# A change to a kernel

A Trainium2 kernel in Tile. Each change is traced through the code before it is run; then its result is given, and at the end why.

## The inputs

From the reference program:

~~~python
D_MODEL = 2048
BATCH = 1
SEQ = 256
DEPTH = 1
GRID_W = 64
HEAD_DIM = 128
N_Q_HEADS = 16
N_KV_HEADS = 4
Q_BLOCK = 128
ROPE_THETA = 10000.0
ROPE_AXIS_DIM = HEAD_DIM // 2
HGRN_HEADS = D_MODEL // 128
HGRN_EXPAND = 128
HGRN_HEAD_V = D_MODEL // HGRN_HEADS
HGRN_CHUNK = 64
D_FF = 4 * D_MODEL
PLE_DIM = 256
EPS = 1e-6
ATTN_Q = N_Q_HEADS * HEAD_DIM
ATTN_KV = N_KV_HEADS * HEAD_DIM
HGRN_K = HGRN_HEADS * HGRN_EXPAND
HGRN_V = HGRN_HEADS * HGRN_HEAD_V
IN_SPLITS = (ATTN_Q, ATTN_KV, ATTN_KV, HGRN_K, HGRN_K, HGRN_K, HGRN_V, HGRN_V, D_MODEL, D_MODEL)
D_IN = ATTN_Q + 2 * ATTN_KV + 3 * HGRN_K + 2 * HGRN_V + 2 * D_MODEL
kernel_name = "hybrid_gqa_axialrope_hgrn2_bidir_gated_merge"
_drawn_inputs = setup_inputs
def setup_inputs(seed: int = 0) -> dict:
    key = jax.random.key(seed)
    ks = jax.random.split(key, 20)
    f32 = jnp.float32
    nrm = lambda k, shape, scale: jax.random.normal(k, shape, f32) * scale
    gain = lambda k, shape: 1.0 + 0.05 * jax.random.normal(k, shape, f32)
    return {
        "x": jax.random.normal(ks[0], (BATCH, SEQ, D_MODEL), f32),
        "p": jax.random.normal(ks[1], (DEPTH, BATCH, SEQ, PLE_DIM), f32),
        "g_mix": gain(ks[2], (DEPTH, D_MODEL)),
        "w_in": nrm(ks[3], (DEPTH, D_MODEL, D_IN), D_MODEL ** -0.5),
        "g_q": gain(ks[4], (DEPTH, HEAD_DIM)),
        "g_k": gain(ks[5], (DEPTH, HEAD_DIM)),
        "w_o_attn": nrm(ks[6], (DEPTH, ATTN_Q, D_MODEL), ATTN_Q ** -0.5),
        "hgrn_lb": nrm(ks[7], (DEPTH + 1, 2, HGRN_K), 0.5),
        "g_hgrn": gain(ks[8], (DEPTH, HGRN_HEAD_V)),
        "w_o_hgrn": nrm(ks[9], (DEPTH, HGRN_V, D_MODEL), HGRN_V ** -0.5),
        "w_out": nrm(ks[10], (DEPTH, D_MODEL, D_MODEL), D_MODEL ** -0.5),
        "g_mlp": gain(ks[11], (DEPTH, D_MODEL)),
        "w_up": nrm(ks[12], (DEPTH, D_MODEL, D_FF), D_MODEL ** -0.5),
        "w_down": nrm(ks[13], (DEPTH, D_FF, D_MODEL), D_FF ** -0.5),
        "g_ple": gain(ks[14], (DEPTH, D_MODEL)),
        "w_ple_gate": nrm(ks[15], (DEPTH, D_MODEL, D_MODEL), D_MODEL ** -0.5),
        "w_ple": nrm(ks[16], (DEPTH, PLE_DIM, D_MODEL), PLE_DIM ** -0.5),
        "g_final": gain(ks[17], (D_MODEL,)),
    }
def setup_inputs(seed=0):
    import zlib
    import numpy as np
    out = dict(_drawn_inputs(seed))
    spreads = {}
    factors = {'g_q': 8.0, 'g_k': 8.0, 'hgrn_lb': 3.826, 'g_hgrn': 3.318, 'g_ple': 26.018}
    for name, (base, spread) in spreads.items():
        noise = np.random.default_rng([zlib.crc32(name.encode()), seed]).standard_normal(out[name].shape)
        drawn = base * np.exp(spread * noise) if base else spread * noise
        out[name] = __import__('jax').numpy.asarray(drawn.astype(out[name].dtype))
    for name, factor in factors.items():
        out[name] = (out[name] * factor).astype(out[name].dtype)
    return out
~~~

## The kernel

This version passes the check below.

~~~python
import numpy as np
import concourse.bass as bass
from concourse import mybir
F32 = mybir.dt.float32
F32R = mybir.dt.float32r
U8 = mybir.dt.uint8
AF = mybir.ActivationFunctionType
ALU = mybir.AluOpType
AX = mybir.AxisListType
PSUM = bass.MemoryType.PSUM
P = 128
D = 2048
S = 256
KT = D // P
NT = S // P
HD = 128
EPS = 1e-6
GROUPS = ["k", "v", "q0", "q1", "q2", "q3"] + [f"{c}{j}" for c in "igab" for j in range(4)]
LEVELS = (1, 2, 4, 8, 16, 32, 64)
MOV_AHEAD = 2
PREP_AHEAD = 1
def build(tc, xT, xtok, pT, gains, gfin_in, ropet, ident_in, masks_in, ghg_in, lb_in,
          w_mov, w_st, w_oa, w_oh, w_out, w_up, w_dn, w_pg, w_ple, out):
    nc = tc.nc
    act, dve, pool, pe, sp = nc.scalar, nc.vector, nc.gpsimd, nc.tensor, nc.sync
    def view(t, off, dims):
        return bass.AP(t.tensor, t.offset + off, [list(t.ap[0])] + [list(d) for d in dims])
    MLP = ("u0", "u1", "d0", "u2", "d1", "u3", "d2", "d3")
    order = []
    def plan(arr, n, j):
        order.extend((arr, j, c) for c in range(n))
    for g in GROUPS[:6]:
        plan("in", 4, GROUPS.index(g))
    for j in range(4):
        for g in "ig":
            plan("in", 4, GROUPS.index(f"{g}{j}"))
        for h in range(4 * j, 4 * j + 4):
            order.extend(("st", 3 * h + a) for a in range(3))
    for j in range(4):
        plan("in", 4, GROUPS.index(f"a{j}"))
        plan("oa", 4, j)
        plan("in", 4, GROUPS.index(f"b{j}"))
        plan("oh", 4, j)
    for j in range(4):
        plan("out", 4, j)
    for step in MLP:
        c = int(step[1])
        if step[0] == "u":
            order.extend(("up", 16 * c + f) for f in range(16))
        else:
            for j in range(4):
                plan("dn", 4, 4 * c + j)
    order += [("ple", 0), ("ple", 1)]
    for j in range(4):
        plan("pg", 4, j)
    aps = {"in": w_mov, "st": w_st, "oa": w_oa, "oh": w_oh, "out": w_out, "up": w_up, "dn": w_dn, "pg": w_pg,
           "ple": w_ple}
    import contextlib
    with contextlib.ExitStack() as es:
        def open_pool(name, bufs=1, **kw):
            st = contextlib.ExitStack()
            p = st.enter_context(tc.tile_pool(name=name, bufs=bufs, **kw))
            return p, st
        cst, st_ = open_pool("cst"); es.enter_context(st_)
        wraw, st_ = open_pool("wraw"); es.enter_context(st_)
        com, st_ = open_pool("com"); es.enter_context(st_)
        big, st_ = open_pool("big", 6); es.enter_context(st_)
        psg, st_ = open_pool("psg", 4, space=PSUM); es.enter_context(st_)
        psm, st_ = open_pool("psm", 4, space=PSUM); es.enter_context(st_)
        cnt = [0]
        def nm(s):
            cnt[0] += 1
            return f"{s}_{cnt[0]}"
        def bigt(dt, shape):
            return big.tile(shape, dt, tag="big", name=nm("big"))
        def gps():
            return psg.tile([P, 512], F32, tag="g", name=nm("g"))
        def mps():
            return psm.tile([P, 512], F32, tag="m", name=nm("m"))
        raws, preps = {}, {}
        pos = [0, 0, 0]
        def load(i):
            key = order[i]
            r = wraw.tile([P, 2048], F32, tag="raw", bufs=3, name=nm("raw"))
            src = aps[key[0]][key[1:]]
            if i == 0:
                sp.dma_start(r[:, :1024], src[:, :1024])
                sp.dma_start(r[:, 1024:], src[:, 1024:])
            else:
                sp.dma_start(r, src)
            raws[i] = r
        def prep(i):
            r = raws.pop(i)
            his, los = [], []
            for hf in range(2):
                sl = r[:, hf * 1024:(hf + 1) * 1024]
                hi = wraw.tile([P, 1024], F32R, tag="hi", bufs=4, name=nm("hi"))
                lo = wraw.tile([P, 1024], F32R, tag="lo", bufs=4, name=nm("lo"))
                act.activation(hi, sl, AF.Copy)
                dve.tensor_tensor(lo, sl, hi, ALU.subtract)
                his.append(hi)
                los.append(lo)
            preps[i] = (his, los)
        def next_w(key):
            i = pos[0]
            assert order[i] == key, (order[i], key)
            while pos[1] < min(len(order), i + 1 + MOV_AHEAD):
                load(pos[1]); pos[1] += 1
            while pos[2] < min(len(order), i + 1 + PREP_AHEAD):
                prep(pos[2]); pos[2] += 1
            pos[0] += 1
            return preps.pop(i)
        clock = [0.0]
        woven = []
        def weave(gen):
            woven.append([gen, 0.0])
        def advance(entry):
            try:
                entry[1] = clock[0] + next(entry[0])
            except StopIteration:
                woven.remove(entry)
        def tick(us):
            clock[0] += us
            for entry in list(woven):
                if clock[0] >= entry[1]:
                    advance(entry)
                    break
        def flush():
            while woven:
                advance(min(woven, key=lambda en: en[1]))
        def wsl(w, k, n):
            per = 1024 // n
            t = w[k // per]
            o = (k % per) * n
            return t[:, o:o + n]
        def xs(X, k):
            return X[k // 8][:, k % 8]
        def gemm_st(key, X, last=None):
            his, los = next_w(key)
            ps = gps()
            for k in range(KT):
                if k == 12 and last:
                    last()
                x = xs(X, k)
                pe.matmul(ps, wsl(his, k, P), x, start=k == 0, stop=False)
                pe.matmul(ps[:, :S], wsl(los, k, P), x[:, 0, :], start=False, stop=k == KT - 1)
                tick(0.327)
            return ps
        def merge(ps, z):
            act.activation(z, ps[:, S:], AF.Copy)
            dve.tensor_tensor(z, ps[:, :S], z, ALU.add)
            return z
        def gemm_mov(arr, j, X, last=None):
            ps = [gps() for _ in range(NT)]
            for c in range(4):
                if c == 3 and last:
                    last()
                his, los = next_w((arr, j, c))
                for a, ws in ((0, his), (1, his), (0, los)):
                    for kk in range(4):
                        k = 4 * c + kk
                        for t in range(NT):
                            pe.matmul(ps[t], xs(X, k)[:, a, t * P:(t + 1) * P], wsl(ws, kk, 512),
                                      start=k == 0 and a == 0 and ws is his, stop=k == KT - 1 and ws is los)
                        tick(0.433)
            return ps
        def proj(g, X):
            return gemm_mov("in", GROUPS.index(g), X)
        def to_T(srcs, X, e0, gain=None):
            yield 2.5
            for e in (e0, e0 + 2):
                tp = mps()
                for a in range(2):
                    for t in range(NT):
                        o = (e - e0 + a) * P
                        pe.transpose(tp[:, a * S + t * P:a * S + (t + 1) * P], srcs[t][:, o:o + P], ident)
                if gain is None:
                    dst = X[e // 8][:, e % 8:e % 8 + 2]
                    tv = tp.rearrange("p (e t) -> p e t", e=2)
                    act.activation(dst[:, :, 0, :], tv, AF.Copy)
                    dve.tensor_tensor(dst[:, :, 1, :], tv, dst[:, :, 0, :], ALU.subtract)
                else:
                    for a in range(2):
                        dst, tv, g = xs(X, e + a), tp[:, a * S:(a + 1) * S], gain[:, e + a:e + a + 1]
                        act.activation(dst[:, 0, :], tv, AF.Copy, scale=g)
                        dve.scalar_tensor_tensor(dst[:, 1, :], tv, g, dst[:, 0, :], ALU.mult, ALU.subtract)
                yield 0.5
        def ctile(shape, dt=F32):
            n = nm("c")
            return cst.tile(shape, dt, tag=n, name=n)
        ph1, st1 = open_pool("ph1", side="right")
        def t1(shape, tag, bufs=1, dt=F32):
            return ph1.tile(shape, dt, tag=tag, bufs=bufs, name=nm(tag))
        gn = ctile([P, 4, KT])
        ident = ctile([P, P])
        ones = ctile([P, 1])
        nhalf = ctile([P, 8])
        masks = ctile([P, len(LEVELS), P], U8)
        ghg = ctile([P, HD])
        lbt = ctile([P, 2, 2, KT])
        rp = t1([P, 2, 2 * NT, HD], "qT")
        mkf = t1([P, len(LEVELS), P], "pt")
        xf = bigt(F32, [P, KT, S])
        xg = bigt(F32, [P, KT, S])
        Hx = [bigt(F32R, [P, 8, 2, S]) for _ in range(2)]
        Hm = [bigt(F32R, [P, 8, 2, S]) for _ in range(2)]
        acc = t1([P, S], "acc")
        quarter = lambda X, qd: X[qd // 2][:, 4 * (qd % 2):4 * (qd % 2) + 4]
        def load_x(qd):
            sp.dma_start(xf[:, 4 * qd:4 * qd + 4], xT[:, 4 * qd:4 * qd + 4])
        def split(X, src, qd):
            hq = quarter(X, qd)
            act.activation(hq[:, :, 0, :], src, AF.Copy)
            dve.tensor_tensor(hq[:, :, 1, :], src, hq[:, :, 0, :], ALU.subtract)
        def scale_x(qd, eng):
            q4 = slice(4 * qd, 4 * qd + 4)
            eng.tensor_tensor(xg[:, q4], xf[:, q4], gn[:, 0, q4].unsqueeze(2).to_broadcast([P, 4, S]), ALU.mult)
            split(Hx, xg[:, q4], qd)
        dve.memset(ones, 1.0)
        dve.memset(nhalf, -0.5)
        sp.dma_start(gn, gains)
        load_x(0)
        load(0)
        load_x(1)
        load_x(2)
        load(1)
        load_x(3)
        pos[1] = 2
        scale_x(0, dve)
        prep(0)
        scale_x(1, dve)
        scale_x(2, pool)
        prep(1)
        scale_x(3, pool)
        pos[2] = 2
        def rsq(outt, v, n):
            pool.tensor_tensor(outt, v, nhalf[:, :n], ALU.pow)
        def token_r(acc, rt):
            ps = mps()
            for t in range(NT):
                pe.matmul(ps[:, t:t + 1], acc[:, t * P:(t + 1) * P], ones, start=True, stop=True)
            dve.tensor_scalar(rt, ps[:, :NT], 1.0 / D, EPS, ALU.mult, ALU.add)
            rsq(rt, rt, NT)
        def bcast_r(rt, R):
            ps = mps()
            for t in range(NT):
                pe.matmul(ps[:, t * P:(t + 1) * P], rt[:, t:t + 1].to_broadcast([P, P]), ident,
                          start=True, stop=True)
            dve.tensor_copy(R, ps[:, :S])
        rtok = ctile([P, NT])
        rtok_s = ctile([P, NT])
        R0 = t1([P, S], "R0")
        ropeg = t1([P, 2, 2, NT, HD], "ropeg")
        lmx = ctile([P, 2, KT])
        lex = ctile([P, 2, 2, KT])
        lsum = ctile([P, 2, KT])
        low = ctile([P, 2, KT])
        oml = ctile([P, 2, KT])
        def setup():
            for ap, src in ((ident, ident_in), (rp, ropet), (mkf, masks_in), (ghg, ghg_in), (lbt, lb_in)):
                sp.dma_start(ap, src)
            yield 5.0
            for qd in range(4):
                sq = xf[:, 4 * qd:4 * qd + 4]
                act.activation(sq, sq, AF.Square)
                pool.tensor_tensor(sq[:, 0:2], sq[:, 0:2], sq[:, 2:4], ALU.add)
                if qd == 0:
                    pool.tensor_tensor(acc, sq[:, 0], sq[:, 1], ALU.add)
                else:
                    pool.tensor_tensor(sq[:, 0], sq[:, 0], sq[:, 1], ALU.add)
                    pool.tensor_tensor(acc, acc, sq[:, 0], ALU.add)
                yield 2.0
            yield 4.0
            token_r(acc, rtok)
            dve.tensor_scalar(rtok_s, rtok, HD ** -0.5, None, ALU.mult)
            for w in (1, 0):
                for t in range(NT):
                    for a in range(2):
                        pool.tensor_tensor(ropeg[:, w, a, t], rp[:, 0, NT * a + t], rp[:, 1, 2 * w + a], ALU.mult)
            yield 8.0
            bcast_r(rtok, R0)
            dve.tensor_copy(masks, mkf)
            for qd in range(4):
                xq = xg[:, 4 * qd:4 * qd + 4]
                pool.tensor_tensor(xq, xq, R0.unsqueeze(1).to_broadcast([P, 4, S]), ALU.mult)
                split(Hm, xq, qd)
                yield 3.0
            dve.tensor_tensor(lmx, lbt[:, 0], lbt[:, 1], ALU.max)
            dve.tensor_tensor(lex, lbt, lmx.unsqueeze(1).to_broadcast([P, 2, 2, KT]), ALU.subtract)
            act.activation(lex, lex, AF.Exp)
            dve.tensor_tensor(lsum, lex[:, 0], lex[:, 1], ALU.add)
            dve.reciprocal(lsum, lsum)
            dve.tensor_tensor(low, lex[:, 0], lsum, ALU.mult)
            dve.tensor_tensor(oml, lex[:, 1], lsum, ALU.mult)
        def heads_T(ps, w, tag):
            zas = []
            for t in range(NT):
                ss = t1([P, 4], "ss", 2)
                scr = t1([P, HD], "scr", 2)
                for h in range(4):
                    act.activation(scr, ps[t][:, h * HD:(h + 1) * HD], AF.Square,
                                   scale=rtok_s[:, t:t + 1], accum_out=ss[:, h:h + 1])
                rs = t1([P, 4], "rs", 2)
                dve.tensor_scalar(rs, ss, EPS, None, ALU.add)
                rsq(rs, rs, 4)
                dve.tensor_scalar(rs, rs, rtok[:, t:t + 1], None, ALU.mult)
                zn = com.tile([P, 4, HD], F32, tag="ya", bufs=2, name=nm("zn"))
                for h in range(4):
                    act.activation(zn[:, h], ps[t][:, h * HD:(h + 1) * HD], AF.Copy, scale=rs[:, h:h + 1])
                za = t1([P, 4, HD], "za", 2)
                zb = t1([P, 4, HD], "zb", 1)
                cg = ropeg[:, w, 0, t].unsqueeze(1).to_broadcast([P, 4, HD])
                dve.tensor_tensor(za, zn, cg, ALU.mult)
                zs = view(zn, HD // 2, [[HD, 4], [-HD // 2, 2], [1, HD // 2]])
                sg = view(ropeg[:, w, 1, t], 0, [[0, 4], [HD // 2, 2], [1, HD // 2]])
                dve.tensor_tensor(zb.rearrange("p h (a b) -> p h a b", a=2), zs, sg, ALU.mult)
                dve.tensor_tensor(za, za, zb, ALU.add)
                zas.append(za)
            yield 6.0
            dstT = t1([P, 4, 2, S], tag, 1, F32R)
            for t in range(NT):
                tp = mps()
                for h in range(4):
                    pe.transpose(tp[:, h * P:(h + 1) * P], zas[t][:, h], ident)
                tv = tp.rearrange("p (h t) -> p h t", h=4)
                hi, lo = (dstT[:, :, a, t * P:(t + 1) * P] for a in range(2))
                act.activation(hi, tv, AF.Copy)
                dve.tensor_tensor(lo, tv, hi, ALU.subtract)
                yield 1.0
            return dstT
        kT = None
        def make_kT(ps):
            nonlocal kT
            kT = yield from heads_T(ps, 1, "kT")
        va = t1([P, NT, 2, 512], "va", 1, F32R)
        TERMS = ((0, 0), (1, 0), (0, 1))
        SC = HD ** -0.5
        def attend(j, ps):
            qT = yield from heads_T(ps, 0, "qT")
            probs, pts = {}, {}
            for i in range(6):
                if i < 4:
                    sc = mps()
                    for t in range(NT):
                        for n, (a, b) in enumerate(TERMS):
                            pe.matmul(sc[:, t * S:(t + 1) * S], qT[:, i, a, t * P:(t + 1) * P], kT[:, j, b],
                                      start=n == 0, stop=n == 2)
                    mx = t1([P, NT], "mx", 2)
                    dve.tensor_reduce(mx, sc.rearrange("p (t s) -> p t s", t=NT), AX.X, ALU.max)
                    dve.tensor_scalar(mx, mx, -SC, None, ALU.mult)
                    pr = com.tile([P, NT, S], F32, tag="yb", bufs=2, name=nm("pr"))
                    sm = t1([P, NT], "sm", 2)
                    for t in range(NT):
                        act.activation(pr[:, t], sc[:, t * S:(t + 1) * S], AF.Exp, bias=mx[:, t:t + 1], scale=SC,
                                       accum_out=sm[:, t:t + 1])
                    dve.reciprocal(sm, sm)
                    for t in range(NT):
                        dve.tensor_scalar(pr[:, t], pr[:, t], sm[:, t:t + 1], None, ALU.mult)
                    probs[i] = pr
                    yield 1.0
                if 0 <= i - 2 < 4:
                    pt = pts.pop(i - 2)
                    av = mps()
                    for s in range(NT):
                        for n, (a, b) in enumerate(TERMS):
                            pe.matmul(av[:, :S], va[:, s, a, j * HD:(j + 1) * HD], pt[:, s, b],
                                      start=s == n == 0, stop=s == NT - 1 and n == 2)
                    o = xs(OA, 4 * j + i - 2)
                    act.activation(o[:, 0, :], av[:, :S], AF.Copy)
                    dve.tensor_tensor(o[:, 1, :], av[:, :S], o[:, 0, :], ALU.subtract)
                    yield 1.0
                if 0 <= i - 1 < 4:
                    pr = probs.pop(i - 1)
                    tp = mps()
                    for s in range(NT):
                        for t in range(NT):
                            pe.transpose(tp[:, s * S + t * P:s * S + (t + 1) * P], pr[:, t, s * P:(s + 1) * P], ident)
                    pt = t1([P, NT, 2, S], "pt", 1, F32R)
                    tv = tp.rearrange("p (s t) -> p s t", s=NT)
                    act.activation(pt[:, :, 0], tv, AF.Copy)
                    dve.tensor_tensor(pt[:, :, 1], tv, pt[:, :, 0], ALU.subtract)
                    pts[i - 1] = pt
                yield 3.0
        weave(setup())
        ps = proj("k", Hx)
        weave(make_kT(ps))
        ps = proj("v", Hx)
        for t in range(NT):
            act.activation(va[:, t, 0], ps[t], AF.Copy, scale=rtok[:, t:t + 1])
            dve.scalar_tensor_tensor(va[:, t, 1], ps[t], rtok[:, t:t + 1], va[:, t, 0], ALU.mult, ALU.subtract)
        OA = [bigt(F32R, [P, 8, 2, S]) for _ in range(2)]
        for j in range(4):
            weave(attend(j, proj(f"q{j}", Hx)))
        ps_i0 = proj("i0", Hm)
        flush()
        st1.close()
        ph2, st2 = open_pool("ph2", side="right")
        def t2(shape, tag, bufs=2, dt=F32):
            return ph2.tile(shape, dt, tag=tag, bufs=bufs, name=nm(tag))
        OH = [bigt(F32R, [P, 8, 2, S]) for _ in range(2)]
        def scan_head(h, q, T, vi, gg):
            hh = h % 4
            KK = t2([P, 2, S], "KK")
            dve.tensor_scalar(KK, T, -1.0, 1.0, ALU.mult, ALU.add)
            KS = t2([P, S], "KS", 1)
            pool.tensor_tensor(KS, KK[:, 0], KK[:, 1], ALU.add)
            QQ = t2([P, 2, S], "QQ")
            dve.tensor_tensor(QQ, q.unsqueeze(1).to_broadcast([P, 2, S]), view(T, S, [[-S, 2], [1, S]]), ALU.mult)
            SD = t2([P, NT, P], "SD")
            tiles = lambda ap: ap[:, :S].rearrange("p (t s) -> p t s", t=NT)
            def merged(t, off, L, n):
                return view(t, off, [[2 * L, n], [S + L, 2], [1, L]])
            def keys(L):
                kc = t2([P, S], "kc")
                act.activation(kc.rearrange("p (n a b) -> p n a b", a=2, b=L), merged(KK, 0, L, S // (2 * L)), AF.Copy)
                return kc
            kc = keys(1)
            yield 4.5
            for li, L in enumerate(LEVELS):
                pl = mps()
                for t in range(NT):
                    pe.matmul(pl[:, t * P:(t + 1) * P], kc[:, t * P:(t + 1) * P], merged(QQ, t * P, L, P // (2 * L)),
                              start=True, stop=True)
                nb = S // L
                kv, qv = merged(KK, 0, L, nb // 2), merged(QQ, 0, L, nb // 2)
                dve.tensor_tensor(kv, kv, view(T, 1, [[2, nb // 2], [nb - 1, 2], [0, L]]), ALU.mult)
                if L < 64:
                    kc = keys(2 * L)
                dve.tensor_tensor(qv, qv, view(T, nb + 1, [[2, nb // 2], [-(nb + 1), 2], [0, L]]), ALU.mult)
                if li == 0:
                    act.activation(SD, tiles(pl), AF.Copy)
                else:
                    dve.copy_predicated(SD, masks[:, li].unsqueeze(1).to_broadcast([P, NT, P]), tiles(pl))
                if L < 64:
                    Tn = t2([P, 2, nb // 2], f"T{2 * L}", 1)
                    pool.tensor_tensor(Tn, view(T, 0, [[nb, 2], [2, nb // 2]]),
                                       view(T, 1, [[nb, 2], [2, nb // 2]]), ALU.mult)
                    T = Tn
                yield 3.0 if L == 1 else 2.0
            pd = mps()
            for t in range(NT):
                pe.matmul(pd[:, t * P:(t + 1) * P], KS[:, t * P:(t + 1) * P], q[:, t * P:(t + 1) * P],
                          start=True, stop=True)
            dve.copy_predicated(SD, masks[:, 0].unsqueeze(1).to_broadcast([P, NT, P]), tiles(pd))
            yield 1.0
            px = mps()
            pe.matmul(px[:, P:2 * P], KK[:, 0, 0:P], QQ[:, 1, P:2 * P], start=True, stop=True)
            pe.matmul(px[:, 0:P], KK[:, 1, P:2 * P], QQ[:, 0, 0:P], start=True, stop=True)
            SX = t2([P, NT, P], "SX", 1)
            act.activation(SX, tiles(px), AF.Copy)
            yield 1.5
            po = mps()
            for t in range(NT):
                ov = po[:, t * P:(t + 1) * P]
                pe.matmul(ov, SD[:, t], vi[:, t, hh * P:(hh + 1) * P], start=True, stop=False)
                pe.matmul(ov, SX[:, t], vi[:, 1 - t, hh * P:(hh + 1) * P], start=False, stop=True)
            ss = t2([P, NT], "ss")
            og = t2([P, NT, P], "og", 1)
            for t in range(NT):
                act.activation(og[:, t], po[:, t * P:(t + 1) * P], AF.Square, scale=HD ** -0.5,
                               accum_out=ss[:, t:t + 1])
            dve.tensor_scalar(ss, ss, EPS, None, ALU.add)
            rsq(ss, ss, NT)
            for t in range(NT):
                dve.scalar_tensor_tensor(og[:, t], po[:, t * P:(t + 1) * P], ss[:, t:t + 1],
                                         gg[:, t, hh * P:(hh + 1) * P], ALU.mult, ALU.mult)
            yield 5.0
            tp = mps()
            for t in range(NT):
                pe.transpose(tp[:, t * P:(t + 1) * P], og[:, t], ident)
            o = xs(OH, h)
            act.activation(o[:, 0, :], tp[:, :S], AF.Copy)
            dve.tensor_tensor(o[:, 1, :], tp[:, :S], o[:, 0, :], ALU.subtract)
        for j in range(4):
            ps = proj(f"i{j}", Hm) if j else ps_i0
            vi = t2([P, NT, 512], "vi")
            for t in range(NT):
                act.activation(vi[:, t], ps[t], AF.Copy)
            ps = proj(f"g{j}", Hm)
            gg = t2([P, NT, 512], "gg")
            for t in range(NT):
                act.activation(gg[:, t], ps[t], AF.Sigmoid)
                dve.tensor_tensor(gg[:, t], ps[t], gg[:, t], ALU.mult)
                g4 = gg[:, t].rearrange("p (h v) -> p h v", h=4)
                pool.tensor_tensor(g4, g4, ghg.unsqueeze(1).to_broadcast([P, 4, HD]), ALU.mult)
            for h in range(4 * j, 4 * j + 4):
                ps = gemm_st(("st", 3 * h), Hm)
                q = t2([P, S], "q")
                sg = t2([P, S], "sg")
                merge(ps, q)
                act.activation(sg, q, AF.Sigmoid)
                dve.tensor_tensor(q, q, sg, ALU.mult)
                T = t2([P, 2, S], "T1")
                for d in range(2):
                    ps = gemm_st(("st", 3 * h + 1 + d), Hm)
                    merge(ps, T[:, d])
                    act.activation(T[:, d], T[:, d], AF.Sigmoid)
                    dve.tensor_scalar(T[:, d], T[:, d], oml[:, d, h:h + 1], low[:, d, h:h + 1], ALU.mult, ALU.add)
                weave(scan_head(h, q, T, vi, gg))
        ctok = lambda tag: [com.tile([P, 512], F32, tag=tag, bufs=2, name=nm(tag)) for _ in range(NT)]
        MX = None
        for j in range(4):
            ya, yb = ctok("ya"), ctok("yb")
            ps = proj(f"a{j}", Hm)
            for t in range(NT):
                act.activation(ya[t], ps[t], AF.Sigmoid)
            ps = gemm_mov("oa", j, OA)
            for t in range(NT):
                dve.tensor_tensor(ya[t], ps[t], ya[t], ALU.mult)
            ps = proj(f"b{j}", Hm)
            for t in range(NT):
                act.activation(yb[t], ps[t], AF.Sigmoid)
            if j == 0:
                flush()
                st2.close()
                ph3, st3 = open_pool("ph3", side="right")
                MX = [ph3.tile([P, 8, 2, S], F32R, tag=f"MX{i}", name=nm("MX")) for i in range(2)]
            ps = gemm_mov("oh", j, OH)
            for t in range(NT):
                dve.tensor_tensor(yb[t], ps[t], yb[t], ALU.mult)
                dve.tensor_tensor(ya[t], ya[t], yb[t], ALU.add)
            weave(to_T(ya, MX, 4 * j))
        xr = bigt(F32, [P, NT, D])
        for t in range(NT):
            sp.dma_start(xr[:, t], xtok[t])
        H1 = [bigt(F32R, [P, 8, 2, S]) for _ in range(2)]
        rows = lambda j: [xr[:, t, 512 * j:512 * j + 512] for t in range(NT)]
        sums = [ctile([P, NT, 4]) for _ in range(3)]
        rr = [ctile([P, NT]) for _ in range(3)]
        def squares(i, j, t):
            act.activation(junk(), rows(j)[t], AF.Square, accum_out=sums[i][:, t, j:j + 1])
        def row_r(i):
            dve.tensor_reduce(rr[i], sums[i], AX.X, ALU.add)
            dve.tensor_scalar(rr[i], rr[i], 1.0 / D, EPS, ALU.mult, ALU.add)
            rsq(rr[i], rr[i], NT)
        junk = lambda: com.tile([P, 512], F32, tag="yb", bufs=2, name=nm("junk"))
        for j in range(4):
            ps = gemm_mov("out", j, MX, last=flush)
            for t in range(NT):
                dve.tensor_tensor(rows(j)[t], ps[t], rows(j)[t], ALU.add)
                squares(0, j, t)
            weave(to_T(rows(j), H1, 4 * j, gn[:, 1]))
        UA = UB = Hp = t4 = None
        r1s = ctile([P, NT])
        for step in MLP:
            c = int(step[1])
            if step[0] == "u":
                for f in range(16):
                    ps = gemm_st(("up", c * 16 + f), H1, last=flush if c == f == 0 else None)
                    if c == f == 0:
                        st3.close()
                        ph4, st4 = open_pool("ph4", side="right")
                        def t4(shape, tag, bufs=2, dt=F32):
                            return ph4.tile(shape, dt, tag=tag, bufs=bufs, name=nm(tag))
                        row_r(0)
                        dve.tensor_tensor(r1s, rr[0], rr[0], ALU.mult)
                        UA = [bigt(F32R, [P, 8, 2, S]) for _ in range(2)]
                        UB = [t4([P, 8, 2, S], f"UB{i}", 1, F32R) for i in range(2)]
                    r = merge(ps, t4([P, S], "r"))
                    uu = t4([P, S], "uu")
                    dve.scalar_tensor_tensor(uu, r, 0.0, r, ALU.max, ALU.mult)
                    u = xs(UA if c % 2 == 0 else UB, f)
                    act.activation(u[:, 0, :], uu, AF.Copy)
                    dve.tensor_tensor(u[:, 1, :], uu, u[:, 0, :], ALU.subtract)
                continue
            if c == 3:
                Hp = [bigt(F32R, [P, 8, 2, S]) for _ in range(2)]
            for j in range(4):
                ps = gemm_mov("dn", 4 * c + j, UA if c % 2 == 0 else UB)
                for t in range(NT):
                    xj = rows(j)[t]
                    dve.scalar_tensor_tensor(xj, ps[t], r1s[:, t:t + 1], xj, ALU.mult, ALU.add)
                    if c == 3:
                        squares(1, j, t)
                if c == 3:
                    weave(to_T(rows(j), Hp, 4 * j, gn[:, 2]))
        pH = bigt(F32R, [P, 2, 2, S])
        pf = com.tile([P, 2, S], F32, tag="ya", bufs=2, name=nm("pf"))
        gfin = bigt(F32, [P, D])
        sp.dma_start(pf, pT)
        sp.dma_start(gfin, gfin_in)
        act.activation(pH[:, :, 0, :], pf, AF.Copy)
        dve.tensor_tensor(pH[:, :, 1, :], pf, pH[:, :, 0, :], ALU.subtract)
        PP = bigt(F32, [P, NT, D])
        for c in range(2):
            his, los = next_w(("ple", c))
            for j in (2 * c, 2 * c + 1):
                ps = [gps() for _ in range(NT)]
                for a, ws in ((0, his), (1, his), (0, los)):
                    for k in range(2):
                        for t in range(NT):
                            pe.matmul(ps[t], pH[:, k, a, t * P:(t + 1) * P], wsl(ws, 2 * (j % 2) + k, 512),
                                      start=k == 0 and a == 0 and ws is his, stop=k == 1 and ws is los)
                        tick(0.433)
                for t in range(NT):
                    act.activation(PP[:, t, 512 * j:512 * j + 512], ps[t], AF.Copy)
        row_r(1)
        for j in range(4):
            ps = gemm_mov("pg", j, Hp, last=flush)
            for t in range(NT):
                z = com.tile([P, 512], F32, tag="ya", bufs=2, name=nm("z"))
                xj = rows(j)[t]
                act.activation(z, ps[t], AF.Sigmoid, scale=rr[1][:, t:t + 1])
                dve.tensor_tensor(z, z, PP[:, t, 512 * j:512 * j + 512], ALU.mult)
                dve.tensor_tensor(xj, xj, z, ALU.add)
                squares(2, j, t)
                if j < 3:
                    pool.tensor_tensor(xj, xj, gfin[:, 512 * j:512 * j + 512], ALU.mult)
        row_r(2)
        for j in range(4):
            for t in range(NT):
                xj, r = rows(j)[t], rr[2][:, t:t + 1]
                if j == 3:
                    dve.scalar_tensor_tensor(xj, xj, r, gfin[:, 512 * j:512 * j + 512], ALU.mult, ALU.mult)
                elif t == 0:
                    dve.tensor_scalar(xj, xj, r, None, ALU.mult)
                else:
                    act.activation(xj, xj, AF.Copy, scale=r)
                sp.dma_start(out[t][:, 512 * j:512 * j + 512], xj)
        st4.close()
def _stationary(w, n):
    return np.ascontiguousarray(w.reshape(KT, P, n, P).transpose(2, 1, 0, 3).reshape(n, P, D))
def _moving(w):
    return np.ascontiguousarray(w.reshape(4, 4, P, -1, 512).transpose(3, 0, 2, 1, 4).reshape(-1, 4, P, D))
def _feat(v):
    return np.moveaxis(v.reshape(v.shape[:-1] + (KT, P)), -1, 0)
def kernel(x, p, g_mix, w_in, g_q, g_k, w_o_attn, hgrn_lb, g_hgrn, w_o_hgrn, w_out,
           g_mlp, w_up, w_down, g_ple, w_ple_gate, w_ple, g_final):
    import concourse.bacc as bacc
    import concourse.tile as tile
    from concourse.bass_utils import run_bass_kernel_spmd
    A = lambda a: np.asarray(a)
    x, p, w_in = A(x)[0], A(p)[0, 0], A(w_in)[0]
    perm = np.concatenate([np.r_[0:32], np.r_[64:96], np.r_[32:64], np.r_[96:128]])
    o = 0
    cols = {}
    for name, n in (("q", 2048), ("k", 512), ("v", 512), ("qr", 2048), ("ff", 2048), ("fb", 2048),
                    ("i", 2048), ("g", 2048), ("ga", 2048), ("gr", 2048)):
        cols[name] = w_in[:, o:o + n]
        o += n
    def hperm(w):
        return w.reshape(D, -1, HD)[:, :, perm].reshape(D, -1)
    cols["q"], cols["k"] = hperm(cols["q"]), hperm(cols["k"])
    w_mov = np.concatenate([_moving(cols[c]) for c in ("k", "v", "q", "i", "g", "ga", "gr")])
    sq, sf, sb = (_stationary(cols[c], 16) for c in ("qr", "ff", "fb"))
    w_st = np.stack([sq, sf, sb], 1).reshape(48, P, D)
    w_dn = _moving(A(w_down)[0].reshape(4, D, D).transpose(1, 0, 2).reshape(D, 4 * D))
    w_pl = np.ascontiguousarray(A(w_ple)[0].reshape(2, P, 2, 2, 512).transpose(2, 1, 3, 0, 4).reshape(2, P, D))
    gains = np.stack([_feat(A(g)) for g in (A(g_mix)[0], A(g_mlp)[0], A(g_ple)[0], A(g_final))], 1)
    t = np.arange(S)
    inv = (10000.0 ** (-np.arange(0, 64, 2, dtype=np.float32) / 64)).astype(np.float32)
    ar = (t // 64).astype(np.float32)[:, None] * inv
    ac = (t % 64).astype(np.float32)[:, None] * inv
    ang = np.concatenate([ar, ac], 1).astype(np.float32)
    cos = np.concatenate([np.cos(ang), np.cos(ang)], 1)
    sin = np.concatenate([-np.sin(ang), np.sin(ang)], 1)
    tok = lambda a: a.reshape(NT, P, HD).transpose(1, 0, 2)
    rope = np.zeros((P, 2, 2 * NT, HD), np.float32)
    rope[:, 0, :NT], rope[:, 0, NT:] = tok(cos), tok(sin)
    for w, g in enumerate((A(g_q)[0], A(g_k)[0])):
        rope[:, 1, 2 * w] = g[perm][None]
        rope[:, 1, 2 * w + 1] = np.roll(g[perm], HD // 2)[None]
    ii = np.arange(P)
    masks = np.stack([ii[:, None] == ii[None]] +
                     [(ii[:, None] // (2 * L) == ii[None] // (2 * L)) & (ii[:, None] // L != ii[None] // L)
                      for L in LEVELS[1:]], 1).astype(np.float32)
    feed = {
        "xT": np.ascontiguousarray(x.reshape(S, KT, P).transpose(2, 1, 0)),
        "xtok": np.ascontiguousarray(x.reshape(NT, P, D)),
        "pT": np.ascontiguousarray(p.reshape(S, 2, P).transpose(2, 1, 0)),
        "gains": np.ascontiguousarray(gains),
        "gfin_in": np.ascontiguousarray(np.broadcast_to(A(g_final)[None], (P, D))),
        "ropet": rope,
        "ident_in": np.eye(P, dtype=np.float32),
        "masks_in": masks,
        "ghg_in": np.ascontiguousarray(np.broadcast_to(A(g_hgrn)[0][None], (P, HD))),
        "lb_in": np.ascontiguousarray(_feat(A(hgrn_lb))),
        "w_mov": w_mov,
        "w_st": w_st,
        "w_oa": _moving(A(w_o_attn)[0]),
        "w_oh": _moving(A(w_o_hgrn)[0]),
        "w_out": _moving(A(w_out)[0]),
        "w_up": _stationary(A(w_up)[0], 64),
        "w_dn": w_dn,
        "w_pg": _moving(A(w_ple_gate)[0]),
        "w_ple": w_pl,
    }
    nc = bacc.Bacc("TRN2", target_bir_lowering=False, num_devices=1)
    args = [nc.dram_tensor(n, a.shape, mybir.dt.from_np(a.dtype), kind="ExternalInput").ap() for n, a in feed.items()]
    out = nc.dram_tensor("out_x", (NT, P, D), F32, kind="ExternalOutput").ap()
    with tile.TileContext(nc) as tc:
        build(tc, *args, out)
    r = run_bass_kernel_spmd(nc, [feed], core_ids=[0])
    return np.asarray(r.results[0]["out_x"]).reshape(1, S, D)
~~~

## The check

Each version is built for the chip and then run in the instruction-level simulator with its race detector on. The run must end, and the outputs must be finite and agree with the reference within bounds. A version can fail by a data race, a semaphore race, a deadlock, NaN or inf, wrong values, a read of memory that it has not written, or a refusal by the build. The simulator fills memory that was never written with NaN and refuses most reads of bytes that still belong to an earlier tile. Tile gives a tile its slot at its first write; tiles of one tag take their slots in the order in which the code first writes them, while other ready work may be reordered; a deadlock over slots is found when the kernel is built.

## Change 1, to the kernel above

~~~diff
--- before.py
+++ after.py
@@ -83,24 +83,21 @@
             key = order[i]
             r = wraw.tile([P, 2048], F32, tag="raw", bufs=3, name=nm("raw"))
             src = aps[key[0]][key[1:]]
-            if i == 0:
-                sp.dma_start(r[:, :1024], src[:, :1024])
-                sp.dma_start(r[:, 1024:], src[:, 1024:])
-            else:
-                sp.dma_start(r, src)
+            sp.dma_start(r, src)
             raws[i] = r
+        def prep_half(i, hf):
+            sl = raws[i][:, hf * 1024:(hf + 1) * 1024]
+            hi = wraw.tile([P, 1024], F32R, tag="hi", bufs=4, name=nm("hi"))
+            lo = wraw.tile([P, 1024], F32R, tag="lo", bufs=4, name=nm("lo"))
+            act.activation(hi, sl, AF.Copy)
+            dve.tensor_tensor(lo, sl, hi, ALU.subtract)
+            his, los = preps.setdefault(i, ([], []))
+            his.append(hi)
+            los.append(lo)
         def prep(i):
-            r = raws.pop(i)
-            his, los = [], []
             for hf in range(2):
-                sl = r[:, hf * 1024:(hf + 1) * 1024]
-                hi = wraw.tile([P, 1024], F32R, tag="hi", bufs=4, name=nm("hi"))
-                lo = wraw.tile([P, 1024], F32R, tag="lo", bufs=4, name=nm("lo"))
-                act.activation(hi, sl, AF.Copy)
-                dve.tensor_tensor(lo, sl, hi, ALU.subtract)
-                his.append(hi)
-                los.append(lo)
-            preps[i] = (his, los)
+                prep_half(i, hf)
+            del raws[i]
         def next_w(key):
             i = pos[0]
             assert order[i] == key, (order[i], key)
@@ -111,6 +108,7 @@
             pos[0] += 1
             return preps.pop(i)
         clock = [0.0]
+        last_mm = [None]
         woven = []
         def weave(gen):
             woven.append([gen, 0.0])
@@ -121,7 +119,7 @@
                 woven.remove(entry)
         def tick(us):
             clock[0] += us
-            for entry in list(woven):
+            for entry in woven[:2]:
                 if clock[0] >= entry[1]:
                     advance(entry)
                     break
@@ -150,19 +148,20 @@
             act.activation(z, ps[:, S:], AF.Copy)
             dve.tensor_tensor(z, ps[:, :S], z, ALU.add)
             return z
-        def gemm_mov(arr, j, X, last=None):
+        def gemm_mov(arr, j, X, last=None, stagger=False):
             ps = [gps() for _ in range(NT)]
             for c in range(4):
                 if c == 3 and last:
                     last()
                 his, los = next_w((arr, j, c))
-                for a, ws in ((0, his), (1, his), (0, los)):
-                    for kk in range(4):
-                        k = 4 * c + kk
-                        for t in range(NT):
-                            pe.matmul(ps[t], xs(X, k)[:, a, t * P:(t + 1) * P], wsl(ws, kk, 512),
-                                      start=k == 0 and a == 0 and ws is his, stop=k == KT - 1 and ws is los)
-                        tick(0.433)
+                for ts in ((0,), (1,)) if stagger and c == 3 else (range(NT),):
+                    for a, ws in ((0, his), (1, his), (0, los)):
+                        for kk in range(4):
+                            k = 4 * c + kk
+                            for t in ts:
+                                last_mm[0] = pe.matmul(ps[t], xs(X, k)[:, a, t * P:(t + 1) * P], wsl(ws, kk, 512),
+                                          start=k == 0 and a == 0 and ws is his, stop=k == KT - 1 and ws is los)
+                            tick(0.216 * len(ts))
             return ps
         def proj(g, X):
             return gemm_mov("in", GROUPS.index(g), X)
@@ -193,7 +192,6 @@
             return ph1.tile(shape, dt, tag=tag, bufs=bufs, name=nm(tag))
         gn = ctile([P, 4, KT])
         ident = ctile([P, P])
-        ones = ctile([P, 1])
         nhalf = ctile([P, 8])
         masks = ctile([P, len(LEVELS), P], U8)
         ghg = ctile([P, HD])
@@ -203,31 +201,36 @@
         xf = bigt(F32, [P, KT, S])
         xg = bigt(F32, [P, KT, S])
         Hx = [bigt(F32R, [P, 8, 2, S]) for _ in range(2)]
-        Hm = [bigt(F32R, [P, 8, 2, S]) for _ in range(2)]
-        acc = t1([P, S], "acc")
+        Hm = []
         quarter = lambda X, qd: X[qd // 2][:, 4 * (qd % 2):4 * (qd % 2) + 4]
         def load_x(qd):
             sp.dma_start(xf[:, 4 * qd:4 * qd + 4], xT[:, 4 * qd:4 * qd + 4])
-        def split(X, src, qd):
-            hq = quarter(X, qd)
+        def split(X, src, qd, part=slice(0, 4)):
+            hq = quarter(X, qd)[:, part]
             act.activation(hq[:, :, 0, :], src, AF.Copy)
             dve.tensor_tensor(hq[:, :, 1, :], src, hq[:, :, 0, :], ALU.subtract)
         def scale_x(qd, eng):
             q4 = slice(4 * qd, 4 * qd + 4)
             eng.tensor_tensor(xg[:, q4], xf[:, q4], gn[:, 0, q4].unsqueeze(2).to_broadcast([P, 4, S]), ALU.mult)
             split(Hx, xg[:, q4], qd)
-        dve.memset(ones, 1.0)
         dve.memset(nhalf, -0.5)
         sp.dma_start(gn, gains)
-        load_x(0)
-        load(0)
+        raws[0] = wraw.tile([P, 2048], F32, tag="raw", bufs=3, name=nm("raw"))
+        for a in range(2):
+            k2, w2 = slice(2 * a, 2 * a + 2), slice(1024 * a, 1024 * a + 1024)
+            sp.dma_start(xf[:, k2], xT[:, k2])
+            sp.dma_start(raws[0][:, w2], w_mov[order[0][1:]][:, w2])
         load_x(1)
+        load(1)
         load_x(2)
-        load(1)
+        load(2)
         load_x(3)
-        pos[1] = 2
-        scale_x(0, dve)
-        prep(0)
+        pos[1] = 3
+        for a in range(2):
+            k2 = slice(2 * a, 2 * a + 2)
+            dve.tensor_tensor(xg[:, k2], xf[:, k2], gn[:, 0, k2].unsqueeze(2).to_broadcast([P, 2, S]), ALU.mult)
+            split(Hx, xg[:, k2], 0, k2)
+            prep_half(0, a)
         scale_x(1, dve)
         scale_x(2, pool)
         prep(1)
@@ -235,12 +238,6 @@
         pos[2] = 2
         def rsq(outt, v, n):
             pool.tensor_tensor(outt, v, nhalf[:, :n], ALU.pow)
-        def token_r(acc, rt):
-            ps = mps()
-            for t in range(NT):
-                pe.matmul(ps[:, t:t + 1], acc[:, t * P:(t + 1) * P], ones, start=True, stop=True)
-            dve.tensor_scalar(rt, ps[:, :NT], 1.0 / D, EPS, ALU.mult, ALU.add)
-            rsq(rt, rt, NT)
         def bcast_r(rt, R):
             ps = mps()
             for t in range(NT):
@@ -249,6 +246,7 @@
             dve.tensor_copy(R, ps[:, :S])
         rtok = ctile([P, NT])
         rtok_s = ctile([P, NT])
+        xss = ctile([P, NT, 2])
         R0 = t1([P, S], "R0")
         ropeg = t1([P, 2, 2, NT, HD], "ropeg")
         lmx = ctile([P, 2, KT])
@@ -259,27 +257,28 @@
         def setup():
             for ap, src in ((ident, ident_in), (rp, ropet), (mkf, masks_in), (ghg, ghg_in), (lbt, lb_in)):
                 sp.dma_start(ap, src)
-            yield 5.0
-            for qd in range(4):
-                sq = xf[:, 4 * qd:4 * qd + 4]
-                act.activation(sq, sq, AF.Square)
-                pool.tensor_tensor(sq[:, 0:2], sq[:, 0:2], sq[:, 2:4], ALU.add)
-                if qd == 0:
-                    pool.tensor_tensor(acc, sq[:, 0], sq[:, 1], ALU.add)
-                else:
-                    pool.tensor_tensor(sq[:, 0], sq[:, 0], sq[:, 1], ALU.add)
-                    pool.tensor_tensor(acc, acc, sq[:, 0], ALU.add)
-                yield 2.0
-            yield 4.0
-            token_r(acc, rtok)
+            yield 12.0
+            xt = bigt(F32, [P, NT, D])
+            for t in range(NT):
+                for a in range(2):
+                    with tc.issue_after(last_mm[0].ins):
+                        xh = xt[:, t, 1024 * a:1024 * a + 1024]
+                        sp.dma_start(xh, xtok[t][:, 1024 * a:1024 * a + 1024])
+                        act.activation(xh, xh, AF.Square, accum_out=xss[:, t, a:a + 1])
+                    yield 2.6
+            dve.tensor_tensor(rtok, xss[:, :, 0], xss[:, :, 1], ALU.add)
+            dve.tensor_scalar(rtok, rtok, 1.0 / D, EPS, ALU.mult, ALU.add)
+            rsq(rtok, rtok, NT)
             dve.tensor_scalar(rtok_s, rtok, HD ** -0.5, None, ALU.mult)
             for w in (1, 0):
                 for t in range(NT):
                     for a in range(2):
                         pool.tensor_tensor(ropeg[:, w, a, t], rp[:, 0, NT * a + t], rp[:, 1, 2 * w + a], ALU.mult)
-            yield 8.0
-            bcast_r(rtok, R0)
+            yield 20.0
+            with tc.issue_after(last_mm[0].ins):
+                bcast_r(rtok, R0)
             dve.tensor_copy(masks, mkf)
+            Hm.extend(bigt(F32R, [P, 8, 2, S]) for _ in range(2))
             for qd in range(4):
                 xq = xg[:, 4 * qd:4 * qd + 4]
                 pool.tensor_tensor(xq, xq, R0.unsqueeze(1).to_broadcast([P, 4, S]), ALU.mult)
@@ -292,7 +291,7 @@
             dve.reciprocal(lsum, lsum)
             dve.tensor_tensor(low, lex[:, 0], lsum, ALU.mult)
             dve.tensor_tensor(oml, lex[:, 1], lsum, ALU.mult)
-        def heads_T(ps, w, tag):
+        def heads_T(ps, w, tag, pause):
             zas = []
             for t in range(NT):
                 ss = t1([P, 4], "ss", 2)
@@ -316,7 +315,7 @@
                 dve.tensor_tensor(zb.rearrange("p h (a b) -> p h a b", a=2), zs, sg, ALU.mult)
                 dve.tensor_tensor(za, za, zb, ALU.add)
                 zas.append(za)
-            yield 6.0
+            yield pause
             dstT = t1([P, 4, 2, S], tag, 1, F32R)
             for t in range(NT):
                 tp = mps()
@@ -326,17 +325,17 @@
                 hi, lo = (dstT[:, :, a, t * P:(t + 1) * P] for a in range(2))
                 act.activation(hi, tv, AF.Copy)
                 dve.tensor_tensor(lo, tv, hi, ALU.subtract)
-                yield 1.0
+                yield 2.0 if t == 0 else 3.0
             return dstT
         kT = None
         def make_kT(ps):
             nonlocal kT
-            kT = yield from heads_T(ps, 1, "kT")
+            kT = yield from heads_T(ps, 1, "kT", 18.0)
         va = t1([P, NT, 2, 512], "va", 1, F32R)
         TERMS = ((0, 0), (1, 0), (0, 1))
         SC = HD ** -0.5
         def attend(j, ps):
-            qT = yield from heads_T(ps, 0, "qT")
+            qT = yield from heads_T(ps, 0, "qT", 7.0)
             probs, pts = {}, {}
             for i in range(6):
                 if i < 4:
@@ -357,7 +356,7 @@
                     for t in range(NT):
                         dve.tensor_scalar(pr[:, t], pr[:, t], sm[:, t:t + 1], None, ALU.mult)
                     probs[i] = pr
-                    yield 1.0
+                    yield 1.5
                 if 0 <= i - 2 < 4:
                     pt = pts.pop(i - 2)
                     av = mps()
@@ -368,7 +367,7 @@
                     o = xs(OA, 4 * j + i - 2)
                     act.activation(o[:, 0, :], av[:, :S], AF.Copy)
                     dve.tensor_tensor(o[:, 1, :], av[:, :S], o[:, 0, :], ALU.subtract)
-                    yield 1.0
+                    yield 1.5
                 if 0 <= i - 1 < 4:
                     pr = probs.pop(i - 1)
                     tp = mps()
@@ -415,7 +414,7 @@
                 act.activation(kc.rearrange("p (n a b) -> p n a b", a=2, b=L), merged(KK, 0, L, S // (2 * L)), AF.Copy)
                 return kc
             kc = keys(1)
-            yield 4.5
+            yield 5.0
             for li, L in enumerate(LEVELS):
                 pl = mps()
                 for t in range(NT):
@@ -436,19 +435,19 @@
                     pool.tensor_tensor(Tn, view(T, 0, [[nb, 2], [2, nb // 2]]),
                                        view(T, 1, [[nb, 2], [2, nb // 2]]), ALU.mult)
                     T = Tn
-                yield 3.0 if L == 1 else 2.0
-            pd = mps()
-            for t in range(NT):
-                pe.matmul(pd[:, t * P:(t + 1) * P], KS[:, t * P:(t + 1) * P], q[:, t * P:(t + 1) * P],
-                          start=True, stop=True)
-            dve.copy_predicated(SD, masks[:, 0].unsqueeze(1).to_broadcast([P, NT, P]), tiles(pd))
-            yield 1.0
+                if L == 2:
+                    pd = mps()
+                    for t in range(NT):
+                        pe.matmul(pd[:, t * P:(t + 1) * P], KS[:, t * P:(t + 1) * P], q[:, t * P:(t + 1) * P],
+                                  start=True, stop=True)
+                    dve.copy_predicated(SD, masks[:, 0].unsqueeze(1).to_broadcast([P, NT, P]), tiles(pd))
+                yield 3.5 if L == 1 else 2.0
             px = mps()
             pe.matmul(px[:, P:2 * P], KK[:, 0, 0:P], QQ[:, 1, P:2 * P], start=True, stop=True)
             pe.matmul(px[:, 0:P], KK[:, 1, P:2 * P], QQ[:, 0, 0:P], start=True, stop=True)
             SX = t2([P, NT, P], "SX", 1)
             act.activation(SX, tiles(px), AF.Copy)
-            yield 1.5
+            yield 2.0
             po = mps()
             for t in range(NT):
                 ov = po[:, t * P:(t + 1) * P]
@@ -464,7 +463,7 @@
             for t in range(NT):
                 dve.scalar_tensor_tensor(og[:, t], po[:, t * P:(t + 1) * P], ss[:, t:t + 1],
                                          gg[:, t, hh * P:(hh + 1) * P], ALU.mult, ALU.mult)
-            yield 5.0
+            yield 4.0
             tp = mps()
             for t in range(NT):
                 pe.transpose(tp[:, t * P:(t + 1) * P], og[:, t], ident)
@@ -596,7 +595,7 @@
                     act.activation(PP[:, t, 512 * j:512 * j + 512], ps[t], AF.Copy)
         row_r(1)
         for j in range(4):
-            ps = gemm_mov("pg", j, Hp, last=flush)
+            ps = gemm_mov("pg", j, Hp, last=flush, stagger=j == 3)
             for t in range(NT):
                 z = com.tile([P, 512], F32, tag="ya", bufs=2, name=nm("z"))
                 xj = rows(j)[t]
~~~

### Trace

1. The hunks, in order.
- `load` drops the split first load; `prep_half` is factored out (tags raw, hi, lo).
- `last_mm` is added; `tick` scans only `woven[:2]`.
- `gemm_mov` gains `stagger` and ticks 0.432 per kk.
- `ones`, `acc` and `token_r` go; `Hm = []`; `split` takes `part`.
- Prologue: `xf` and `raws[0]` load in halves, `load(2)` comes early, `pos[1] = 3`.
- `setup` builds `rtok` from a new big tile `xt` and `xss`; `Hm` is allocated later; pauses become 12, 2.6, 20.
- `heads_T` and `attend` pauses change.
- `scan_head`: the `pd` diagonal moves to `L == 2`.
- The last `pg` gemm is staggered.

2. Prologue. Raw holds chunks 0, 1, 2 in `bufs=3`. `next_w(0)` wants `pos[1] < 3`, already met; `next_w(1)` loads chunk 3 into chunk 0's slot, whose readers `prep_half(0, a)` were traced. `preps[0]` holds two halves, as `wsl(ws, kk, 512)` needs. `split(Hx, xg[:, k2], 0, k2)` has shape [P,2,S] on both sides and covers k = 0..3. All written before read.

3. The clock decides trace order. One `gemm_mov` is 48 ticks of 0.432 = 20.736; tick n is at 0.432n. `setup` first advances at tick 1 (after a matmul, so `last_mm[0]` is set), next due 12.432.
- Tick 29 (12.528): half (0,0), due 15.128.
- Tick 36 (15.552): half (0,1), due 18.152.
- Tick 43 (18.576): half (1,0), due 21.176.
- `proj("k")` ends at tick 48 (20.736); `weave(make_kT(ps))` appends an entry due at 0.0.

4. Is `rtok` written in trace order before `heads_T` reads it? Tick 49 is 21.168. `setup` is due at 21.176, and 21.168 < 21.176, so it is skipped. The loop goes to the second entry of `woven[:2]`, `make_kT`, and advances it. Checking tick 43: 36 × 0.432 = 15.552, plus 2.6 = 18.152; tick 42 is 18.144, short; tick 43 is 18.576. Tick 35 is 15.12 < 15.128, short; tick 28 is 12.096 < 12.432. Each wait of 2.6 needs seven ticks, since six give 2.592. `0.216 * len(ts)` with `ts = range(NT)` is 0.432. The count holds.

5. At tick 49 `heads_T(ps, 1, "kT", 18.0)` traces up to `yield pause`. It contains `act.activation(scr, ..., AF.Square, scale=rtok_s[:, t:t + 1], ...)`, `dve.tensor_scalar(rs, rs, rtok[:, t:t + 1], None, ALU.mult)` and `cg = ropeg[:, w, 0, t]`. At this point `setup` has traced three of four halves. Half (1,1) comes at tick 50 (21.6), due 24.2; `dve.tensor_tensor(rtok, xss[:, :, 0], xss[:, :, 1], ALU.add)`, `rtok_s` and the `ropeg` products come at tick 57 (24.624). No line traced earlier writes `rtok`, `rtok_s` or `ropeg`. Dependencies follow trace order, so these reads have no producer, and the later writes are ordered after them. The read of `rtok_s` precedes its first write on every schedule.

6. The original differs: `setup` ran at tick 1, then 5.433 → tick 13 (5.629), then every 2.0 (five ticks): ticks 18, 23, 28 for the other quarters, tick 33 to reach `yield 4.0` (14.289, due 18.289), tick 43 for `token_r` and `ropeg`. That is before tick 49, so the changed pauses removed this ordering.

7. How does it show? A tile gets its slot at its first write, and `rtok_s` has none when it is read. The access is a read of memory never written: either refused as such, or returning the NaN fill, which goes through `ss`, `rs`, `kT`, the scores, `OA` and the output. Whether the builder rejects a read before the first write at build time is not in the printed lines, and the Trainium skill does not say.

8. Could anything stop the build first? Big tag, six slots. First writes: `xf`, `xg`, `Hx[0]`, `Hx[1]`, `xt` (tick 29), five live. `setup` resumes at 44.624, tick 104 (44.928), in `proj("q0")`: `Hm[0]` takes the sixth slot; `Hm[1]` takes `xf`'s, released after `scale_x(3)`. `OA[0]` and `OA[1]` need `xt` (released after the squares) and `xg` (released after the last `split(Hm, ...)`, about tick 125). `OA[0]` is first written in `attend(0)`, woven after tick 144. No slot cycle. `xt` is 2 × 2048 × 4 = 16384 bytes, the size of the other big tiles named here.

9. `rp` shares tag "qT" with one slot; its readers (tick 57) precede the first `qT` write. `mkf` shares "pt"; `dve.tensor_copy(masks, mkf)` at tick 104 precedes any `pt`. `Hm` is filled long before `proj("i0", Hm)` at tick 289. The `va` writes read `rtok` after tick 96, which follows its write. `make_kT` resumes at 39.168, tick 91, then tick 96, and returns `kT` at about tick 103, before `attend(0)`. PSUM tag g: the k pair is read at tick 49, v uses the other two slots.

10. `tc.issue_after(last_mm[0].ins)` adds edges only for instructions on the tensor engine: none in the `xt` block, and for `bcast_r` an edge to an earlier matmul, which forms no cycle here: the slots that matmul needs are freed by readers that do not depend on `bcast_r`. Whether `.ins` exists on the returned object is not shown.

11. `woven[:2]` in phase one. An `attend` lasts about 7 + 2 + 3 + 4×1.5 + 4×1.5 + 6×3 = 42, plus rounding, against 20.7 per projection. `attend(2)`, woven at tick 240 (103.7), may find `attend(0)` (started 62.6) and `attend(1)` still ahead and so start late; `proj("i0")` needs its PSUM slots only at tick 289, and `attend(0)` ends near tick 255. `attend(3)` is similar with `flush()` behind it. Overlapping attends on the one-slot "qT" tag: `attend(1)` writes `qT` near 90.4, while `attend(0)` reads `qT[:, 3]` near 75 + 4.8 + 4.8 + 6.5 = 91 or later. A slot deadlock there is possible if later work of `attend(0)` depends on something queued behind; other ready work may be reordered, so it is not certain.

12. The diagonal move. `SD` is written whole at `li == 0`; at `L == 2` mask 0 overwrites the diagonal. Later masks require `ii // L` to differ between row and column, so they leave the diagonal alone. `KS` and `q` are not modified by the levels. Values are unchanged.

13. Stagger: for c == 3, t = 0 runs its twelve matmuls with `stop` at k = 15 on `los`, then t = 1; separate PSUM tiles, `start` only at k = 0. Sums are the same.

14. Weighing. Certain on every schedule: `heads_T` for k reads `rtok_s`, `rtok` and `ropeg` before any write, by a margin of 21.168 against 21.176 in who advances and eight ticks in when the write is traced. Possible only: a slot deadlock around "qT", or a build refusal of the same unwritten read. The forecast is a failure by a read of never-written memory, first at `scale=rtok_s[:, t:t + 1]`, with NaN as the second most likely label.

Verdict before the run: it reads memory that it has not written, or goes out of bounds (chance of passing: 4 in 100).

### Result

The version read memory that it had not written, or went out of bounds.

~~~text
RuntimeError: Attempt to read data for sbuf tensor c_25_134 (id: 30) accessed memory that's uninitialized
~~~

## Trying a fix

Steps 4, 5 and 14 hold. Counting the `nm` calls gives `rtok_s` the name `c_25`, the tensor of the message. `heads_T` reads it at tick 49, while `setup`, slowed by `yield 12.0` and four `yield 2.6`, writes it only at tick 57.

~~~diff
--- before.py
+++ after.py
@@ -258,5 +258,5 @@
             for ap, src in ((ident, ident_in), (rp, ropet), (mkf, masks_in), (ghg, ghg_in), (lbt, lb_in)):
                 sp.dma_start(ap, src)
-            yield 12.0
+            yield 10.0
             xt = bigt(F32, [P, NT, D])
             for t in range(NT):
@@ -266,5 +266,5 @@
                         sp.dma_start(xh, xtok[t][:, 1024 * a:1024 * a + 1024])
                         act.activation(xh, xh, AF.Square, accum_out=xss[:, t, a:a + 1])
-                    yield 2.6
+                    yield 2.0
             dve.tensor_tensor(rtok, xss[:, :, 0], xss[:, :, 1], ALU.add)
             dve.tensor_scalar(rtok, rtok, 1.0 / D, EPS, ALU.mult, ALU.add)
~~~

The halves are now traced at ticks 25, 30, 35 and 40, and `rtok`, `rtok_s` and `ropeg` at tick 45, four ticks before `make_kT` starts. `setup` resumes at tick 92 and ends at tick 120, before `attend(0)` is woven, so later trace order stays as it was built. The run got past the build, which makes a slot deadlock unlikely. A second fault hidden behind this read remains the main risk. Chance of passing: 88 in 100.

The patched version passed the check.

The run confirms the new order: the writes of `rtok`, `rtok_s` and `ropeg` are traced at tick 45, and `heads_T` first reads them at tick 49. That cures the fault in this version, which was not run on a chip. It keeps `issue_after`, the big tile `xt` and the `yield 20.0`, and shortens only the first pause of `setup` and the pause after each half. Order still rests on the tick count, also for the `va` reads of `rtok`. Neither hunk was tested alone.

## Why change 1 failed

The rule comes from the code: `tick` fixes the order in which woven generators are traced, and a read traced before the first write of its tile has no producer to wait on. Before the change only the shorter pauses of `setup` protected these lines; they put the writes at tick 43.

A chip would be harmed too (not run): the scales and rope tables for `kT` would be stale SBUF bytes.

The trace in hindsight. The forecast was right, and steps 3 to 5 decided it. Two side counts are off, and neither changes the verdict. Step 8 says five big tiles are live at tick 29, but the last reader of `xf` is `scale_x(3, pool)`, traced before tick 1. Step 11 ends `attend(0)` near tick 255, where a recount gives tick 248.

The 21.168 against 21.176 margin of steps 4 and 14 was not decisive: had `setup` won tick 49, `make_kT` would have advanced at tick 50, still before the write.

The result settles step 7: the read was refused as uninitialized before NaN spread. It settles step 10, which left `.ins` open: the kernel built. The "qT" slot deadlock of step 11 was a guess on rough times; the patched version keeps the `attend` pauses and `woven[:2]`, and it built and ran, so it does not have that deadlock.

To carry over. When a change alters what fixes the trace order of woven generators, such as the `yield` pauses, the tick size, the entries that `tick` scans or the place of a `weave`, recount the tick at which each shared tile is first written and the tick at which another generator first reads it; the write must be traced first.
